# A change to a kernel

A Trainium2 kernel in Tile. Each change is traced through the code before it is run; then its result is given, and at the end why.

## The inputs

From the reference program:

~~~python
D_MODEL = 1024
BATCH = 1
SEQ = 256
DEPTH = 2
RW_HEADS = 8
RW_HEAD_DIM = 64
RW_WIDTH = RW_HEADS * RW_HEAD_DIM
RW_DECAY_LORA = 64
RW_AAA_LORA = 64
RW_VRES_LORA = 32
RW_GATE_LORA = 160
RW_SPLITS = (RW_WIDTH, RW_WIDTH, RW_WIDTH, RW_DECAY_LORA, RW_AAA_LORA, RW_GATE_LORA)
RW_COLS = 3 * RW_WIDTH + RW_DECAY_LORA + RW_AAA_LORA + RW_GATE_LORA
GN_EPS = 64e-5
SSD_HEADS = 16
SSD_HEAD_DIM = 64
SSD_WIDTH = SSD_HEADS * SSD_HEAD_DIM
SSD_GROUPS = 4
SSD_STATE = 128
SSD_CONV = 4
SSD_CHUNK = 128
SSD_XBC = SSD_WIDTH + 2 * SSD_GROUPS * SSD_STATE
SSD_SPLITS = (SSD_WIDTH, SSD_XBC, SSD_HEADS)
SSD_COLS = SSD_WIDTH + SSD_XBC + SSD_HEADS
FOX_HEADS = 8
FOX_HEAD_DIM = 64
FOX_WIDTH = FOX_HEADS * FOX_HEAD_DIM
FOX_BLOCK = 128
FOX_SPLITS = (FOX_WIDTH, FOX_WIDTH, FOX_WIDTH, FOX_HEADS)
FOX_COLS = 3 * FOX_WIDTH + FOX_HEADS
N_BRANCH = 3
GATE_COLS = N_BRANCH * D_MODEL
IN_SPLITS = (RW_COLS, SSD_COLS, FOX_COLS, GATE_COLS)
FFN_DENSE = 2816
N_EXPERTS = 8
TOP_K = 2
~~~

The reference program's inputs, by name, type and shape:

~~~text
x: float32 [1, 256, 1024]
c: float32 [1, 1024]
ada_w: float32 [2, 1024, 6144]
ada_b: float32 [2, 6144]
norm_mix: float32 [2, 1024]
norm_ffn: float32 [2, 1024]
w_in: float32 [2, 1024, 9528]
rw_mu: float32 [2, 1824]
rw_w0: float32 [2, 512]
rw_w_up: float32 [2, 64, 512]
rw_a0: float32 [2, 512]
rw_a_up: float32 [2, 64, 512]
rw_g_up: float32 [2, 160, 512]
rw_k_k: float32 [2, 512]
rw_k_a: float32 [2, 512]
rw_r_k: float32 [2, 8, 64]
rw_lnx_w: float32 [2, 512]
rw_lnx_b: float32 [2, 512]
rw_v0: float32 [1, 512]
rw_v_down: float32 [1, 1024, 32]
rw_v_up: float32 [1, 32, 512]
ssd_conv_w: float32 [2, 4, 2048]
ssd_conv_b: float32 [2, 2048]
ssd_dt_bias: float32 [2, 16]
ssd_a_log: float32 [2, 16]
ssd_d: float32 [2, 16]
ssd_norm: float32 [2, 1024]
fox_f_bias: float32 [2, 8]
fox_q_gain: float32 [2, 64]
fox_k_gain: float32 [2, 64]
gate_b: float32 [2, 3072]
proj_rw: float32 [2, 512, 1024]
proj_ssd: float32 [2, 1024, 1024]
proj_fox: float32 [2, 512, 1024]
w_out: float32 [2, 1024, 1024]
ffn_w_gu: float32 [1, 1024, 5632]
ffn_w_down: float32 [1, 2816, 1024]
moe_router: float32 [1, 1024, 8]
moe_w_gu: float32 [1, 8, 1024, 7168]
moe_w_down: float32 [1, 8, 3584, 1024]
~~~

## The kernel

This version passes the check below. Parts that the changes do not touch are left out, as marked.

~~~python
import math
from contextlib import ExitStack
import concourse.bass as bass
import concourse.tile as tile
from concourse import mybir
from concourse._compat import with_exitstack
F32 = mybir.dt.float32
F32R = mybir.dt.float32r
BF16 = mybir.dt.bfloat16
I32 = mybir.dt.int32
U8 = mybir.dt.uint8
AF = mybir.ActivationFunctionType
ALU = mybir.AluOpType
AX = mybir.AxisListType.X
PSUM = bass.MemoryType.PSUM
P = 128
T = 256
D = 1024
KD = D // P
EPS = 1e-6
GN_EPS = 64e-5
KAPPA = 0.5 * math.exp(-0.5)
RW = 512
SSD_OFF = 1824
XBC_OFF = SSD_OFF + 1024
FOX_OFF = XBC_OFF + 2048
FOX_W = 1560
GATE_OFF = FOX_OFF + FOX_W
FFN = 2816
EXPERTS = 8
FFE = 3584
ATANH_TERMS = 8
NSPLIT = 4
NUNIT = 16
NSSD = 7
@with_exitstack
def trunk(
    ctx: ExitStack, tc: tile.TileContext,
    x, c, ada_w, ada_b, norm_mix, norm_ffn, w_in, rw_mu, rw_w0, rw_w_up, rw_a0, rw_a_up,
    rw_g_up, rw_k_k, rw_k_a, rw_r_k, rw_lnx_w, rw_lnx_b, rw_v0, rw_v_down, rw_v_up,
    ssd_conv_w, ssd_conv_b, ssd_dt_bias, ssd_a_log, ssd_d, ssd_norm,
    fox_f_bias, fox_q_gain, fox_k_gain, gate_b, proj_rw, proj_ssd, proj_fox, w_out,
    ffn_w_gu, ffn_w_down, moe_router, moe_w_gu, moe_w_down, out, dbg=None, stop=None,
):
    nc = tc.nc
    pe, act, dve, pool = nc.tensor, nc.scalar, nc.vector, nc.gpsimd
    cst = ctx.enter_context(tc.tile_pool(name="cst", bufs=1))
    per = ctx.enter_context(tc.tile_pool(name="per", bufs=1))
    psum = ctx.enter_context(tc.tile_pool(name="psum", bufs=1, space=PSUM))
    serial = [0]
    def nm(s):
        serial[0] += 1
        return f"{s}_{serial[0]}"
    def dump(name, ap):
        if dbg and name in dbg:
            nc.sync.dma_start(dbg[name], ap if ap.dtype == F32 else ap.bitcast(F32))
    def const(name, shape, dtype=F32):
        return cst.tile(shape, dtype, name=name, tag=name)
    def keep(tag, shape, dtype=F32, bufs=1):
        return per.tile(shape, dtype, name=nm(tag), tag=tag, bufs=bufs)
    def small(cols, key="", bufs=4):
        return per.tile([P, cols], F32, name=nm("sm"), tag=f"sm{key}{cols}", bufs=bufs)
    def dbank():
        return psum.tile([P, 512], F32, name=nm("pd"), tag="pd", bufs=2)
    def mbank():
        return psum.tile([P, 512], F32, name=nm("pm"), tag="pm", bufs=4)
    def sbank():
        return psum.tile([P, 512], F32, name=nm("ps"), tag="ps", bufs=2)
    ident = const("ident", [P, P])
    pool.memset(ident, 0.0)
    pool.affine_select(out=ident, in_=ident, compare_op=ALU.not_equal, fill=1.0, base=0,
                       pattern=[[-1, P]], channel_multiplier=1)
    ones = const("ones", [P, P])
    pool.memset(ones, 1.0)
    mhalf = const("mhalf", [P, 64])
    pool.memset(mhalf, -0.5)
    wstack = ctx.enter_context(ExitStack())
    stage = [wstack.enter_context(tc.tile_pool(name="wts", bufs=1)), 3, NSPLIT, 512]
    def mm(o, lhsT, rhs, start=True, stop=True):
        pe.matmul(o, lhsT, rhs, start=start, stop=stop)
    def mm3(o, a, b, start, stop):
        mm(o, a[0], b[0], start, False)
        mm(o, a[0], b[1], False, False)
        mm(o, a[1], b[0], False, stop)
    def transpose(o, i, n=P):
        pe.transpose(o, i, ident[:n, :n])
    def rsq(dst, src):
        pool.tensor_tensor(dst, src, mhalf[:src.shape[0], :src.shape[1]], op=ALU.pow)
    def raw_piece(k, w):
        raw = stage[0].tile([P, 2048], F32, name=nm("raw"), tag="raw", bufs=stage[1])
        return raw[:, :k * w].rearrange("p (k w) -> p k w", k=k)
    def load_raw(src, k, w):
        v = raw_piece(k, w)
        nc.sync.dma_start(v, src)
        return v
    def split_part(raw):
        k, w = raw.shape[1:]
        hi, lo = [stage[0].tile([P, stage[3]], F32R, name=nm(n), tag=n, bufs=stage[2])[:, :k * w].rearrange("p (k w) -> p k w", k=k)
                  for n in ("hi", "lo")]
        act.activation(hi, raw, AF.Copy)
        dve.tensor_sub(lo, raw, hi.bitcast(F32))
        return hi, lo
    def rows(src, r0, n, w0, w):
        return src[r0:r0 + n, w0:w0 + w].rearrange("(k p) w -> p k w", p=P)
    class Scope:
        def __init__(self, name, stack):
            self.pool = stack.enter_context(tc.tile_pool(name=name, bufs=1))
        def __call__(self, tag, shape, dtype=F32, bufs=1):
            return self.pool.tile(shape, dtype, name=nm(tag), tag=tag, bufs=bufs)
    def unit(mx, a, b, dtype=F32):
        return mx("u", [P, a, b], dtype, bufs=NUNIT)
    xr = keep("xr", [P, 2, D])
# ... lines 113 to 131 left out
    def mod_put(l, part, half, ps):
        o = part * 8 + half * 4
        return dve.tensor_tensor(mods[l][part][:, half * 4:half * 4 + 4], ps, adab[l][:, o:o + 4], op=ALU.add)
    mod_raw, mod_late = [], []
    def mod_load(sc, deep):
        l, part, half = mod_queue.pop(0)
        c0 = part * D + half * 512
        raws = []
        for k0 in range(0, KD, 1 if deep else 2):
            if deep:
                raw = sc("u", [P, 1, 512], bufs=NUNIT)
            else:
                raw = sc("araw", [P, 2, 512], bufs=2)
            nc.gpsimd.dma_start(raw, rows(ada_w[l], k0 * P, raw.shape[1] * P, c0, 512))
            raws += [raw[:, i, :] for i in range(raw.shape[1])]
        mod_raw.append((raws, (l, part, half)))
    def mod_add(sc, raws, key):
        for kt, raw in enumerate(raws):
            if kt == 0:
                acc = sc("u", [P, 512], bufs=NUNIT) if sc is mx else sc("macc", [P, 512], bufs=2)
                dve.tensor_scalar_mul(acc, raw, silc[:, kt:kt + 1])
            else:
                dve.scalar_tensor_tensor(acc, raw, silc[:, kt:kt + 1], acc, op0=ALU.mult, op1=ALU.add)
        mod_late.append((acc, *key))
    def mod_finish():
        if mod_late:
            acc, l, part, half = mod_late.pop(0)
            ps = dbank()
            for j in range(4):
                mm(ps[:, j:j + 1], acc[:, j * P:(j + 1) * P], ones[:, 0:1])
            mod_put(l, part, half, ps[:, 0:4])
    def mod_half_pe(mx, l, part, half):
        ps = mbank()
        for kg in range(2):
            raw = load_raw(rows(ada_w[l], kg * 512, 512, part * D + half * 512, 512), 4, 512)
            for q in range(4):
                mm(ps[32 * q:32 * q + 32, :], silc[:, 4 * kg + q:4 * kg + q + 1].broadcast_to([P, 32]), raw[:, q, :], kg == 0, kg == 1)
        acc = mx("u", [P, 512], bufs=NUNIT)
        act.activation(acc, ps, AF.Copy, scale=1.0 / 32)
        ps = dbank()
        for j in range(4):
            mm(ps[:, j:j + 1], acc[:, j * P:(j + 1) * P], ones[:, 0:1])
        return mod_put(l, part, half, ps[:, 0:4])
    stack = ExitStack()
    mx = Scope("mix0", stack)
# ... lines 177 to 181 left out
    NMIX, NFFN, SNORM, CONVB, GATEB, QG, KG = 47, 55, 63, 71, 87, 111, 112
    CONVW = 0
    def load_params(l):
        queues = [nc.scalar, nc.gpsimd] if l == 0 else [nc.gpsimd]
        def dm(o, i):
            queues.append(queues.pop(0))
            queues[-1].dma_start(o, i)
        pr = keep("h32", [P, P], bufs=2)
        pool.memset(pr, 0.0)
        def put(at, vec, n):
            dm(pr[at:at + n, :], vec.rearrange("(r f) -> r f", f=P))
# ... lines 193 to 198 left out
        dm(pr[RK:RK + 4, :], rw_r_k[l].rearrange("(j h) f -> j (h f)", h=2))
        put(LNW, rw_lnx_w[l], 4)
        put(LNB, rw_lnx_b[l], 4)
        if l > 0:
            put(V0, rw_v0[l - 1], 4)
        put(NMIX, norm_mix[l], 8)
        put(NFFN, norm_ffn[l], 8)
        put(SNORM, ssd_norm[l], 8)
        put(CONVB, ssd_conv_b[l], 16)
        put(GATEB, gate_b[l], 24)
        for h in range(2):
            dm(pr[QG:QG + 1, h * 64:h * 64 + 64], fox_q_gain[l:l + 1, :])
            dm(pr[KG:KG + 1, h * 64:h * 64 + 64], fox_k_gain[l:l + 1, :])
        pb = keep("h32", [P, P], bufs=2)
        pool.memset(pb, 0.0)
        dm(pb[CONVW:CONVW + 64, :], ssd_conv_w[l].rearrange("k (r f) -> (k r) f", f=P))
        pp = keep("pp", [P, P])
        pph = keep("pph", [P, P])
        pq = keep("pq", [P, P])
        pqh = keep("pqh", [P, P])
        ps = mbank()
        transpose(ps[:, 0:P], pr)
        transpose(ps[:, P:2 * P], pb)
        act.activation(pp, ps[:, 0:P], AF.Copy)
        act.activation(pq, ps[:, P:2 * P], AF.Copy)
        dve.tensor_scalar_mul(pph, pp, 0.5)
        dve.tensor_scalar_mul(pqh, pq, 0.5)
        omu = keep("omu", [P, 15])
        dve.tensor_scalar(omu, pp[:, MU:MU + 15], -1.0, 1.0, op0=ALU.mult, op1=ALU.add)
        c2 = keep("c2", [P, 4])
        dve.tensor_scalar(c2, pph[:, KA:KA + 4], -1.0, 1.0, op0=ALU.mult, op1=ALU.add)
        hrow = keep("hrow", [P, 56])
        dm(hrow[:, 0:16], ssd_dt_bias[l].partition_broadcast(P))
        dm(hrow[:, 16:24], fox_f_bias[l].partition_broadcast(P))
        dm(hrow[:, 24:40], ssd_a_log[l].partition_broadcast(P))
        dm(hrow[:, 40:56], ssd_d[l].partition_broadcast(P))
        aneg = keep("aneg", [P, 16])
        act.activation(aneg, hrow[:, 24:40], AF.Exp)
        dve.tensor_scalar_mul(aneg, aneg, -1.0)
        dcol = keep("dcol", [P, 8])
        dv = hrow[:, 40:56].rearrange("p (j h) -> p j h", h=2)
        for h in range(2):
            dve.tensor_copy(dcol[h * 64:h * 64 + 64, :], dv[h * 64:h * 64 + 64, :, h])
        qg = keep("qg", [P, 2])
        pool.memset(qg, 1.0)
        dve.tensor_scalar(qg[0:64, 0:1], pp[0:64, QG:QG + 1], 0.125, None, op0=ALU.mult)
        dve.tensor_copy(qg[0:64, 1:2], pp[0:64, KG:KG + 1])
        return dict(pp=pp, pph=pph, pq=pq, pqh=pqh, omu=omu, c2=c2, hrow=hrow, aneg=aneg, dcol=dcol, qg=qg)
    def load_lora(l):
        wau = keep("wau", [P, RW])
        nc.gpsimd.dma_start(wau[0:64, :], rw_w_up[l])
        nc.gpsimd.dma_start(wau[64:128, :], rw_a_up[l])
        gu0 = keep("gu0", [P, RW])
        nc.gpsimd.dma_start(gu0, rw_g_up[l, 0:128, :])
        gu1 = keep("gu1", [32, RW])
        nc.gpsimd.dma_start(gu1, rw_g_up[l, 128:160, :])
        return wau, gu0, gu1
    mod_queue = [(l, p, h) for l, parts in ((0, (2, 4, 3, 5)), (1, (1, 0, 2, 4, 3, 5))) for p in parts for h in range(2)]
    def mod_next(sc, deep=False):
        mod_finish()
        if deep and mod_raw:
            mod_add(sc, *mod_raw.pop(0))
        if mod_queue:
            mod_load(sc, deep)
        if not deep and mod_raw:
            mod_add(sc, *mod_raw.pop(0))
    def mod_flush(sc):
        while mod_raw:
            mod_add(sc, *mod_raw.pop(0))
        while mod_late:
            mod_finish()
    def mod_row(dgs, l, part, scale, row):
        for half in range(2):
            dg = dgs()
            m = mods[l][part][:, half * 4:half * 4 + 4]
            dve.tensor_tensor(dg, ident.unsqueeze(1).broadcast_to([P, 4, P]), m.unsqueeze(2).broadcast_to([P, 4, P]), op=ALU.mult)
            ps = dbank()
            mm(ps, ones, dg.rearrange("p a b -> p (a b)"))
            act.activation(row[half], ps, AF.Copy, scale=scale)
    def mod_affine(l, p_scale, p_shift, gain):
        a = keep(f"ma{p_scale}", [P, KD])
        dve.scalar_tensor_tensor(a, mods[l][p_scale], 1.0, gain, op0=ALU.add, op1=ALU.mult)
        return a, mods[l][p_shift]
    def xnorm(xn):
        ss = small(2)
        for t in range(2):
            act.activation(xn[:, t, :], xr[:, t, :], AF.Square, accum_out=ss[:, t:t + 1])
        dve.tensor_scalar(ss, ss, 1.0 / D, EPS, op0=ALU.mult, op1=ALU.add)
        rs = small(2)
        rsq(rs, ss)
        for t in range(2):
            dve.tensor_scalar_mul(xn[:, t, :], xr[:, t, :], rs[:, t:t + 1])
        return xn
    def affine_split(ps, a, b, hi, lo):
        w = ps.shape[-1]
        h32 = keep("h32", [P, T], bufs=2)[:, :w]
        dve.tensor_scalar(h32, ps, a, b, op0=ALU.mult, op1=ALU.add)
        act.activation(hi, h32, AF.Copy)
        dve.tensor_sub(lo, h32, hi.bitcast(F32))
    def norm_cols(aff, xn):
        xnorm(xn)
        for k2 in range(KD // 2):
            ps = mbank()
            for k in range(2):
                for t in range(2):
                    transpose(ps[:, k * T + t * P:k * T + (t + 1) * P], xn[:, t, (2 * k2 + k) * P:(2 * k2 + k + 1) * P])
            for k in range(2):
                kt = 2 * k2 + k
                affine_split(ps[:, k * T:(k + 1) * T], aff[0][:, kt:kt + 1], aff[1][:, kt:kt + 1], hh[:, kt, :], hl[:, kt, :])
    def accumulate(o, raw, y):
        kin, w = raw.shape[1:]
        step = min(kin, stage[3] // w)
        for k0 in range(0, kin, step):
            hi, lo = split_part(raw[:, k0:k0 + step, :])
            for k in range(step):
                kt = k0 + k
                mm3(o, (hi[:, k, :], lo[:, k, :]), (y[0][:, kt, :], y[1][:, kt, :]), kt == 0, kt == kin - 1)
    def stationary(raw, n, evac):
        ps = dbank()
        for q in range(0, n, P):
            m = min(P, n - q)
            o = ps[:m, q * 2:q * 2 + T]
            accumulate(o, raw[:, :, q:q + m], (hh, hl))
            evac(q // P, o)
    def project_cols(wsrc, c0, n, evac):
        for p0 in range(0, n, 256):
            w = min(256, n - p0)
            stationary(load_raw(rows(wsrc, 0, D, c0 + p0, w), KD, w), w, lambda i, ps: evac(p0 // P + i, ps))
    def project_rows(wsrc, c0, y):
        raw = load_raw(rows(wsrc, 0, D, c0, 256), KD, 256)
        ps = [dbank()[:, :256], sbank()[:, :256]]
        for kg in range(4):
            hi, lo = split_part(raw[:, 2 * kg:2 * kg + 2, :])
            for t in range(2):
                tb = slice(t * P, (t + 1) * P)
                for k in range(2):
                    kt = 2 * kg + k
                    mm3(ps[t], (y[0][:, kt, tb], y[1][:, kt, tb]), (hi[:, k, :], lo[:, k, :]), kt == 0, kt == KD - 1)
        return ps
    def split(src, hi, lo):
        act.activation(hi, src, AF.Copy)
        dve.tensor_sub(lo, src, hi.bitcast(F32))
# ... lines 341 to 363 left out
    def pair(a, b):
        return keep(a, [P, KD, T], F32R), keep(b, [P, KD, T], F32R)
    def hblock(hb):
        return slice(hb * 64, hb * 64 + 64)
# ... lines 368 to 385 left out
        def shift(dst, ps, i):
            m = ps.shape[0]
            act.activation(dst, ps, AF.Copy, scale=omu[:m, i:i + 1])
            dve.scalar_tensor_tensor(dst[:, 1:T], ps[:, 0:T - 1], pp[:m, MU + i:MU + i + 1], dst[:, 1:T], op0=ALU.mult, op1=ALU.add)
# ... lines 390 to 404 left out
    def rwkv_half(mx, l, prm, lora, jp, shift, wa, gl, vd, vup, y):
        pp, pph, c2 = prm["pp"], prm["pph"], prm["c2"]
        wau, gu0, gu1 = lora
        J = range(2)
        u = lambda: unit(mx, 2, T)
        col = lambda a, base, jj: a[:, base + 2 * jp + jj:base + 2 * jp + jj + 1]
        k, r = u(), u()
# ... lines 412 to 432 left out
        L = u()
# ... lines 434 to 459 left out
        rsq(rs, ss)
        rx = unit(mx, 2, 256)
        dve.tensor_copy(rx.rearrange("p t (h f) -> p (t h) f", f=64), rs.unsqueeze(2).broadcast_to([P, 8, 64]))
        ps = mbank().rearrange("p (j t) -> p j t", j=2)
# ... lines 464 to 482 left out
        for jj in J:
            dve.scalar_tensor_tensor(rk[:, jj, :], r[:, jj, :], col(pp, RK, jj), kn[:, jj, :], op0=ALU.mult, op1=ALU.mult)
        vrow, brow = unit(mx, 2, 256), unit(mx, 2, 256)
        ps = mbank().rearrange("p (c f) -> p c f", c=2)
        for ch in range(2):
# ... lines 488 to 495 left out
        s0 = mx("s0", [P, 2, 64])
        yrow = unit(mx, 2, 256)
        bc4 = lambda a: a.unsqueeze(1).broadcast_to([P, 4, P])
        heads = [(q // 2, hblock(q % 2), slice(q * 64, q * 64 + 64)) for q in range(4)]
# ... lines 500 to 507 left out
                    ps = mbank()
                    hp = hblock(hb)
                    for jj in J:
                        mm(ps[:, jj * 256:jj * 256 + 256], src[hp, jj, cs], ar[jj][hp, ch, :, :])
                    dve.copy_predicated(dst.rearrange("p (j b) m t -> p j b (m t)", b=2)[:, :, hb],
                                        mmask.rearrange("p m t -> p (m t)").unsqueeze(1).broadcast_to([P, 2, 2 * P]),
                                        ps.rearrange("p (q m) -> p q m", q=2))
            mbs.append(mats[:, 0])
            mks.append(mats[:, 1])
        for ch in range(2):
            tm, um = unit(mx, 4, P), unit(mx, 4, P)
            tms.append(tm)
            ums.append(um)
            pool.tensor_copy(tm, bc4(ident))
            pool.tensor_copy(um, bc4(ident))
            dve.copy_predicated(um, bc4(ztmask[0]), mbs[ch][:, :, 0, :])
            py = four()
            for q in range(4):
                transpose(py[:, q, :], mbs[ch][:, q, 0, :])
            dve.copy_predicated(tm, bc4(zmask[0]), py)
        for lv in range(1, 6):
            yas = []
            for ch in range(2):
                py = four()
                for q in range(4):
                    mm(py[:, q, :], mbs[ch][:, q, 0, :], tms[ch][:, q, :])
                yas.append(unit(mx, 4, P))
                act.activation(yas[ch], py, AF.Copy)
            for ch in range(2):
                pz = four()
                for q in range(4):
                    mm(pz[:, q, :], ums[ch][:, q, :], yas[ch][:, q, :])
                dve.copy_predicated(tms[ch], bc4(zmask[lv]), pz)
            for ch in range(2):
                pz = four()
                for q in range(4):
                    transpose(pz[:, q, :], tms[ch][:, q, :])
                act.activation(ums[ch], pz, AF.Copy)
        h0, h1 = slice(0, 64), slice(64, 128)
        for ch in range(2):
            py = mbank()[:, :256].rearrange("p (q t) -> p q t", q=4)
            for q in range(4):
                mm(py[h1, q, :], mbs[ch][:, q, 0, h1], tms[ch][:, q, h0])
            ya = unit(mx, 4, 64)
            act.activation(ya[h1], py[h1], AF.Copy)
            pz = mbank()[:, :256].rearrange("p (q t) -> p q t", q=4)
            for q in range(4):
                mm(pz[h0, q, :], ya[h1, q, :], ums[ch][h1, q, h1])
            act.activation(ums[ch][h0, :, h1], pz[h0], AF.Copy)
        for ch in range(2):
            mb, mk, um = mbs[ch], mks[ch], ums[ch]
            pb = [mbank().rearrange("p (q f) -> p q f", f=64) for _ in range(2)]
            halves = lambda a, i: a.rearrange("p (j b) f -> p j b f", b=2)[:, :, i]
            for q, (jj, hp, f) in enumerate(heads):
                o = pb[q % 2][:, jj, :]
                mm(o, mk[:, q, 0, :], vrow[:, ch, f], True, ch == 0)
                if ch == 1:
                    mm(o, ar[jj][hp, 1, 0, :], s0[hp, jj, :], False, True)
            rr = mx("rr", [P, 4, 64])
            for hb in range(2):
                act.activation(halves(rr, hb), pb[hb][:, 0:2, :], AF.Copy)
            psa = mbank().rearrange("p (q f) -> p q f", f=64)
            for q in range(4):
                mm(psa[:, q, :], um[:, q, :], rr[:, q, :])
            sa = mx("sa", [P, 4, 64])
            act.activation(sa, psa[:, 0:4, :], AF.Copy)
            for q, (jj, hp, f) in enumerate(heads):
                o = pb[q % 2][:, 2 + jj, :]
                mm(o, mb[:, q, 1, :], sa[:, q, :], True, False)
                mm(o, mk[:, q, 1, :], vrow[:, ch, f], False, ch == 0)
                if ch == 1:
                    mm(o, ar[jj][hp, 1, 1, :], s0[hp, jj, :], False, True)
            for hb in range(2):
                act.activation(halves(yrow[:, ch, :].rearrange("p (q f) -> p q f", f=64), hb), pb[hb][:, 2:4, :], AF.Copy)
            if ch == 0:
                pst = mbank().rearrange("p (q f) -> p q f", f=64)
                for q, (jj, hp, f) in enumerate(heads):
                    mm(pst[hp, jj, :], brow[:, 0, f], sa[:, q, :], True, False)
                    mm(pst[hp, jj, :], brow[:, 1, f], vrow[:, 0, f], False, True)
                dve.tensor_tensor(s0, pst[:, 0:2, :], dec0.unsqueeze(2).broadcast_to([P, 2, 64]), op=ALU.mult)
        yg = yrow.rearrange("p c (h f) -> p (c h) f", f=64)
        mean, var, rs = small(8, "r"), small(8, "r"), small(8, "r")
        dve.tensor_reduce(mean, yg, AX, ALU.add)
        dve.tensor_scalar_mul(mean, mean, 1.0 / 64)
        bc8 = lambda a: a.unsqueeze(2).broadcast_to([P, 8, 64])
        dve.tensor_tensor(yg, yg, bc8(mean), op=ALU.subtract)
        sq = unit(mx, 8, 64)
        act.activation(sq, yg, AF.Square)
        dve.tensor_reduce(var, sq, AX, ALU.add)
        dve.tensor_scalar(var, var, 1.0 / 64, GN_EPS, op0=ALU.mult, op1=ALU.add)
        rsq(rs, var)
        dve.tensor_tensor(yg, yg, bc8(rs), op=ALU.mult)
        yt = u()
        for jj in J:
            j = 2 * jp + jj
            js = slice(j * P, (j + 1) * P)
            ps = mbank()
            for ch in range(2):
                transpose(ps[:, ch * P:(ch + 1) * P], yrow[:, ch, jj * P:(jj + 1) * P])
            act.activation(yt[:, jj, :], ps[:, :T], AF.Identity, scale=col(pp, LNW, jj), bias=col(pp, LNB, jj))
            mm(ps[:, T:], bones, rk[:, jj, :])
            bo = mx("t1", [P, T], bufs=2)
            dve.tensor_mul(bo, ps[:, T:], v[:, jj, :])
            dve.tensor_add(yt[:, jj, :], yt[:, jj, :], bo)
            pg = mbank()[:, :T]
            mm(pg, gu0[:, js], gl[:, 0, :], True, False)
            mm(pg, gu1[:, js], gl[0:32, 1, :], False, True)
            dve.tensor_mul(yt[:, jj, :], yt[:, jj, :], pg)
        jh = slice(2 * jp, 2 * jp + 2)
        split(yt, y[:, 0, jh, :], y[:, 1, jh, :])
        dump(f"yrw{l}{jp}", yt)
    def ssd(mx, l, prm, dtr):
        hrow, aneg = prm["hrow"], prm["aneg"]
        dtx, dta, nac = small(32, "s", 10), small(32, "s", 10), small(32, "s", 10)
        c2h = "p (c h) -> p c h"
        dve.tensor_tensor(dtx.rearrange(c2h, c=2), dtr[:, :, 0:16], hrow[:, 0:16].unsqueeze(1).broadcast_to([P, 2, 16]), op=ALU.add)
        dt = softplus(dtx, 32, "s")
        dve.tensor_tensor(dta.rearrange(c2h, c=2), dt.rearrange(c2h, c=2), aneg.unsqueeze(1).broadcast_to([P, 2, 16]), op=ALU.mult)
        ps = sbank()
        mm(ps[:, 0:32], uincl, dta)
        mm(ps[:, 32:48], ones, dta[:, 0:16])
        dve.tensor_scalar_mul(nac, ps[:, 0:32], -1.0)
        dte = small(16, "s")
        dve.tensor_tensor(dte, ps[:, 32:48], nac[:, 0:16], op=ALU.add)
        act.activation(dte, dte, AF.Exp)
        yh = mx("ysh", [P, KD, T], F32R)
        yl = mx("ysl", [P, KD, T], F32R)
        return [yh, yl], lambda g: ssd_group(mx, l, prm, g, dt, dta, nac, dte, yh, yl)
    def ssd_group(mx, l, prm, g, dt, dta, nac, dte, yh, yl):
# ... lines 637 to 640 left out
        def conv(q, ps):
            i = tiles[q]
            cu = mx("cu", [P, T], bufs=2)
            act.activation(cu, ps, AF.Identity, scale=pqh[:, CONVW + 48 + i:CONVW + 49 + i], bias=pph[:, CONVB + i:CONVB + i + 1])
            for s in range(1, 4):
                w = CONVW + 16 * (3 - s) + i
                dve.scalar_tensor_tensor(cu[:, s:T], ps[:, 0:T - s], pqh[:, w:w + 1], cu[:, s:T], op0=ALU.mult, op1=ALU.add)
            th = mx("zt", [P, T], bufs=2)
            act.activation(th, cu, AF.Tanh)
            dve.scalar_tensor_tensor(xb[:, q, :], th, 1.0, cu, op0=ALU.add, op1=ALU.mult)
# ... lines 651 to 666 left out
        brow, prev = sb[:, 0, :], sb[:, 1:3, :].rearrange("p a b -> p (a b)")
        sc = sv(4, P)
        cb, xe = sc[:, 0:2, :], sc[:, 2:4, :].rearrange("p a b -> p (a b)")
        ps = sbank().rearrange("p (a b) -> p a b", a=4)
        for ch in range(2):
# ... lines 672 to 682 left out
        for ch in range(2):
# ... lines 684 to 693 left out
            psd = seg()
            mm(psd.rearrange("p e t -> p (e t)"), identb, nmt.rearrange("p e t -> p (e t)"), True, False)
            for e in range(4):
                mm(psd[:, e, :], hc(dta, ch)[:, e:e + 1].broadcast_to([P, P]), uincl, False, e == 3)
            wm = sv(4, P)
            for e in range(4):
# ... lines 700 to 702 left out
            for e in range(4):
                o = py[hblock(e % 2), (e // 2) * P:(e // 2) * P + P]
                f = slice(e * 64, e * 64 + 64)
                mm(o, xdt[:, ch, f], wm[:, e, :], True, ch == 0)
                if ch == 1:
                    mm(o, prev[:, f], ce[:, e, :], False, True)
            for q in range(2):
                dve.scalar_tensor_tensor(y1[:, q, cs], xb[:, q, cs], dcol[:, 2 * g + q:2 * g + q + 1], py[:, q * P:(q + 1) * P], op0=ALU.mult, op1=ALU.add)
        def gate(i, ps):
            zt = mx("zt", [P, T], bufs=2)
            act.activation(zt, ps, AF.Tanh, scale=0.5)
            dve.scalar_tensor_tensor(zt, zt, 1.0, ps, op0=ALU.add, op1=ALU.mult)
            dve.scalar_tensor_tensor(y1[:, i, :], y1[:, i, :], 0.5, zt, op0=ALU.mult, op1=ALU.mult)
# ... lines 716 to 733 left out
    def fox(mx, l, prm, dtr):
        hrow, qg = prm["hrow"], prm["qg"]
        fx = small(16, "f", 10)
        dve.tensor_tensor(fx.rearrange("p (c h) -> p c h", c=2), dtr[:, :, 16:24], hrow[:, 16:24].unsqueeze(1).broadcast_to([P, 2, 8]), op=ALU.add)
        dve.tensor_scalar_mul(fx, fx, -1.0)
        nlf = softplus(fx, 16, "f")
        y = mx("b8", [P, 2, 4, T], F32R, bufs=3)
        return [y[:, 0], y[:, 1]], lambda hf: fox_half(mx, l, qg, nlf, hf, y)
    def fox_half(mx, l, qg, nlf, hf, y):
        qkv = []
        ss, rs = small(16, "f", 10), small(16, "f", 10)
        for g in range(3):
            ps = project_rows(w_in[l], FOX_OFF + 16 + g * 512 + hf * 256, (hh, hl))
            o = unit(mx, 2, 256)
            for t in range(2):
                act.activation(o[:, t, :], ps[t], AF.Copy)
            if g < 2:
                sq = unit(mx, 2, 256)
                act.activation(sq, o, AF.Square)
                dve.tensor_reduce(ss[:, g * 8:g * 8 + 8], sq.rearrange("p t (h f) -> p (t h) f", f=64), AX, ALU.add)
# ... lines 754 to 759 left out
        for jj in range(2):
            j = 2 * hf + jj
            ka, qa = unit(mx, 2, T), unit(mx, 2, T)
            pool.memset(qa[64:65], 1.0)
            for e in range(2):
                h = 2 * j + e
                f = slice((2 * jj + e) * 64, (2 * jj + e) * 64 + 64)
                ps = mbank()
                for t in range(2):
                    transpose(ps[0:64, t * P:(t + 1) * P], qkv[1][:, t, f])
                    transpose(ps[0:64, T + t * P:T + (t + 1) * P], qkv[0][:, t, f])
                mm(ps[64:65, 0:P], nlf[:, h:h + 1], uincl)
                mm(ps[64:65, P:2 * P], nlf[:, 8 + h:9 + h], uincl, True, False)
                mm(ps[64:65, P:2 * P], nlf[:, h:h + 1], ones, False, True)
                act.activation(ka[0:65, e, :], ps[0:65, 0:T], AF.Copy, scale=qg[0:65, 1:2])
                act.activation(qa[0:64, e, :], ps[0:64, T:], AF.Copy, scale=qg[0:64, 0:1])
            po = mbank()[:, :T]
            for t in range(2):
                n = P * (t + 1)
                psc = mbank().rearrange("p (e k) -> p e k", e=2)
                for e in range(2):
                    mm(psc[:, e, :n], qa[0:65, e, t * P:(t + 1) * P], ka[0:65, e, :n], True, False)
                    mm(psc[:, e, t * P:n], identb, nmq, False, True)
                nmx, sm, rc = small(2, "f", 9), small(2, "f", 9), small(2, "f", 9)
                dve.tensor_reduce(nmx, psc[:, :, :n], AX, ALU.max, negate=True)
                pr = unit(mx, 2, T)
                for e in range(2):
                    act.activation(pr[:, e, :n], psc[:, e, :n], AF.Exp, bias=nmx[:, e:e + 1], accum_out=sm[:, e:e + 1])
                dve.reciprocal(rc, sm)
                dve.tensor_tensor(pr[:, :, :n], pr[:, :, :n], rc.unsqueeze(2).broadcast_to([P, 2, n]), op=ALU.mult)
                pt = mbank().rearrange("p (e s q) -> p e s q", e=2, s=2)
                for e in range(2):
                    for s in range(t + 1):
                        transpose(pt[:, e, s, :], pr[:, e, s * P:(s + 1) * P])
                pts = mx("u", [P, 2, 2, P], bufs=NUNIT)
                act.activation(pts[:, :, :t + 1, :], pt[:, :, :t + 1, :], AF.Copy)
                for e in range(2):
                    f = slice((2 * jj + e) * 64, (2 * jj + e) * 64 + 64)
                    for s in range(t + 1):
                        mm(po[hblock(e), t * P:(t + 1) * P], qkv[2][:, s, f], pts[:, e, s, :], s == 0, s == t)
            act.activation(y[:, 0, j, :], po, AF.Copy)
            dve.tensor_sub(y[:, 1, j, :], po, y[:, 0, j, :].bitcast(F32))
    def merge(mx, l, prm, b, merged, y, wp, kin):
        for q in range(4):
            graw = load_raw(rows(w_in[l], 0, D, GATE_OFF + b * D + q * 256, 256), KD, 256)
            praw = load_raw(rows(wp, 0, kin * P, q * 256, 256), kin, 256)
            for o in range(2):
                jo = 2 * q + o
                oc = slice(o * P, (o + 1) * P)
                ps = dbank()
                accumulate(ps[:, :T], graw[:, :, oc], (hh, hl))
                gt = mx("gt", [P, T], bufs=2)
                act.activation(gt, ps[:, :T], AF.Tanh, scale=0.5, bias=prm["pph"][:, GATEB + b * 8 + jo:GATEB + b * 8 + jo + 1])
                accumulate(ps[:, T:], praw[:, :, oc], y)
                if b == 0:
                    dve.scalar_tensor_tensor(merged[:, jo, :], gt, 1.0, ps[:, T:], op0=ALU.add, op1=ALU.mult)
                else:
                    dve.scalar_tensor_tensor(gt, gt, 1.0, ps[:, T:], op0=ALU.add, op1=ALU.mult)
                    dve.tensor_add(merged[:, jo, :], merged[:, jo, :], gt)
            if l == 0 and b > 0:
                mod_next(mx, True)
    def project_out(mx, l, merged, gm, mh, ml):
        for j in range(0, KD, 2):
            split(merged[:, j:j + 2, :], mh[:, j:j + 2, :], ml[:, j:j + 2, :])
        for q in range(4):
            qs = slice((q % 2) * 256, (q % 2) * 256 + 256)
            ps = project_rows(w_out[l], q * 256, (mh, ml))
            tmp = unit(mx, 2, 256)
            for t in range(2):
                dve.tensor_tensor(tmp[:, t, :], ps[t], gm[q // 2][:, qs], op=ALU.mult)
            xq = xr[:, :, q * 256:(q + 1) * 256]
            dve.tensor_add(xq, xq, tmp)
    def ffn(ff, w_gu, w_down, gf):
        acc = [mbank() for _ in range(4)]
        steps = FFN // 256
        def up(s):
            ps = []
            for side in range(2):
                raw = load_raw(rows(w_gu, 0, D, side * FFN + s * 256, 256), KD, 256)
                b = (dbank, sbank)[side]()
                for o in range(2):
                    accumulate(b[:, o * T:(o + 1) * T], raw[:, :, o * P:(o + 1) * P], (hh, hl))
                ps.append(b)
            a = ff("fa", [P, 512], bufs=2)
            act.activation(a, ps[0], AF.Silu)
            dve.tensor_mul(a, a, ps[1])
            ah = ff("fah", [P, 2, T], F32R, bufs=2)
            al = ff("fal", [P, 2, T], F32R, bufs=2)
            split(a, ah.rearrange("p k t -> p (k t)"), al.rearrange("p k t -> p (k t)"))
            return ah, al
        def down(s, ah, al):
            raw = load_raw(rows(w_down, s * 256, 256, 0, D), 2, D)
            for k in range(2):
                for hf in range(2):
                    hi, lo = split_part(raw[:, k:k + 1, hf * 512:hf * 512 + 512])
                    for t in range(2):
                        tb = slice(t * P, (t + 1) * P)
                        mm3(acc[2 * t + hf], (ah[:, k, tb], al[:, k, tb]), (hi[:, 0, :], lo[:, 0, :]),
                            s == 0 and k == 0, s == steps - 1 and k == 1)
        a = up(0)
        for s in range(steps):
            nxt = up(s + 1) if s + 1 < steps else None
            down(s, *a)
            a = nxt
            mod_next(ff)
            if s == 0:
                mod_row(lambda: ff("dg", [P, 4, P]), 0, 5, 1.0, [gf[:, 0:512], gf[:, 512:D]])
        for t in range(2):
            for hf in range(2):
                hs = slice(hf * 512, hf * 512 + 512)
                tmp = ff("otmp", [P, 512], bufs=2)
                dve.tensor_mul(tmp, acc[2 * t + hf], gf[:, hs])
                dve.tensor_add(xr[:, t, hs], xr[:, t, hs], tmp)
    def moe(ff, xn, aff, router, w_gu, w_down, gf):
        rt = ff("rt", [P, KD, EXPERTS])
        nc.gpsimd.dma_start(rt, router.rearrange("(k p) e -> p k e", p=P))
        ps = mbank()
        for t in range(2):
            tb = slice(t * P, (t + 1) * P)
            o = ps[:, t * 8:t * 8 + 8]
            for kt in range(KD):
                mm(o, hh[:, kt, tb].bitcast(F32), rt[:, kt, :], kt == 0, False)
                mm(o, hl[:, kt, tb].bitcast(F32), rt[:, kt, :], False, kt == KD - 1)
        lg = ff("lg", [P, 2, 8])
        act.activation(lg.rearrange("p t e -> p (t e)"), ps[:, :16], AF.Copy)
        tri = ff("tri", [P, 8, 8])
        pool.affine_select(out=tri, in_=ones[:, 0:64].rearrange("p (a b) -> p a b", a=8), compare_op=ALU.is_gt, fill=0.0, base=0,
                           pattern=[[1, 8], [-1, 8]], channel_multiplier=0)
        iota = ff("iota", [P, P])
        iotai = ff("iotai", [P, P], I32)
        pool.iota(iotai, pattern=[[1, P]], base=0, channel_multiplier=0)
        dve.tensor_copy(iota, iotai)
        lge = lg.rearrange("p t e -> p (t e)").unsqueeze(2).broadcast_to([P, 16, 8])
        gt = ff("gtc", [P, 2, 8, 8])
        ge = ff("gec", [P, 2, 8, 8])
        for t in range(2):
            other = lg[:, t, :].unsqueeze(1).broadcast_to([P, 8, 8])
            mine = lg[:, t, :].unsqueeze(2).broadcast_to([P, 8, 8])
            dve.tensor_tensor(gt[:, t], other, mine, op=ALU.is_gt)
            dve.tensor_tensor(ge[:, t], other, mine, op=ALU.is_equal)
            dve.tensor_tensor(ge[:, t], ge[:, t], tri, op=ALU.mult)
        fl = "p t a b -> p (t a) b"
        dve.tensor_add(gt.rearrange(fl), gt.rearrange(fl), ge.rearrange(fl))
        sel = ff("sel", [P, 2, 8])
        self_ = sel.rearrange("p t e -> p (t e)")
        dve.tensor_reduce(self_, gt.rearrange(fl), AX, ALU.add)
        dve.tensor_scalar(self_, self_, 2.0, None, op0=ALU.is_lt)
        nmx, sm = small(2), small(2)
        dve.tensor_reduce(nmx, lg, AX, ALU.max, negate=True)
        comb = ff("comb", [P, 2, 8])
        for t in range(2):
            act.activation(comb[:, t, :], lg[:, t, :], AF.Exp, bias=nmx[:, t:t + 1])
        dve.tensor_mul(comb, comb, sel)
        dve.tensor_reduce(sm, comb, AX, ALU.add)
        dve.reciprocal(sm, sm)
        dve.tensor_tensor(comb, comb, sm.unsqueeze(2).broadcast_to([P, 2, 8]), op=ALU.mult)
        dump("comb", comb)
        ps = mbank()
        mm(ps[:, 0:8], ustr, sel[:, 0, :])
        mm(ps[:, 8:16], ustr, sel[:, 1, :], True, False)
        mm(ps[:, 8:16], ones, sel[:, 0, :], False, True)
        mm(ps[:, 16:24], ones, sel[:, 0, :], True, False)
        mm(ps[:, 16:24], ones, sel[:, 1, :], False, True)
        pos = ff("pos", [P, 2, 8])
        dve.tensor_copy(pos.rearrange("p t e -> p (t e)"), ps[:, 0:16])
# ... lines 925 to 969 left out
        def down(e, s, a, py):
            pt = sbank()
            for k in range(4):
                transpose(pt[:, k * P:(k + 1) * P], a[:, k * P:(k + 1) * P])
            ah = ff("fah", [P, 4, P], F32R, bufs=2)
            al = ff("fal", [P, 4, P], F32R, bufs=2)
            act.activation(ah.rearrange("p k t -> p (k t)"), pt, AF.Copy)
            dve.tensor_sub(al.rearrange("p k t -> p (k t)"), pt, ah.rearrange("p k t -> p (k t)").bitcast(F32))
            for k2 in range(2):
                hi, lo = split_part(load_raw(rows(w_down[e], s * 512 + k2 * 256, 256, 0, D), 2, D))
                for k in range(2):
                    kt = 2 * k2 + k
                    for hf in range(2):
                        hs = slice(hf * 512, hf * 512 + 512)
                        mm3(py[hf], (ah[:, kt, :], al[:, kt, :]), (hi[:, k, hs], lo[:, k, hs]), s == 0 and kt == 0, s == steps - 1 and kt == 3)
        def scatter(py, slt, sw):
            for hf in range(2):
                hs = slice(hf * 512, hf * 512 + 512)
                yw = ff("yw", [P, 512], bufs=2)
                act.activation(yw, py[hf], AF.Copy, scale=sw)
                for t in range(2):
                    po = sbank()
                    mm(po, slt[:, t, :], yw)
                    dve.tensor_add(facc[:, t, hs], facc[:, t, hs], po)
        steps = FFE // 512
        def experts(again=False):
            got = {0: gather(0)}
            pend = None
            for e in range(EXPERTS):
                for s in range(steps):
# ... lines 1000 to 1002 left out
                    if s == 0:
                        py = [dbank() for _ in range(2)]
                    if s == 2 and e == 0 and not again:
                        mod_row(lambda: ff("dg", [P, 4, P]), 1, 5, 1.0, [gf[:, 0:512], gf[:, 512:D]])
                    if s == 3 and e + 1 < EXPERTS:
                        got[e + 1] = gather(e + 1)
                    pend = (e, s, a, py, got[e])
            finish(*pend)
        def finish(e, s, a, py, g):
            down(e, s, a, py)
            if s == steps - 1:
                scatter(py, *g[2:])
        experts()
        if stop != "noover":
            over = nc.values_load(mosti[0:1, 0:1], min_val=0, max_val=T)
            with tc.If(over > P):
                dve.tensor_scalar_add(pos, pos, -float(P))
                experts(True)
        for t in range(2):
            dve.tensor_mul(facc[:, t, :], facc[:, t, :], gf)
# ... lines 1023 to 1026 left out
    for l in range(2):
# ... lines 1028 to 1033 left out
        with stack:
            norm_cols(mod_affine(l, 1, 0, prm["pp"][:, NMIX:NMIX + 8]), mx("b8", [P, 2, D], bufs=3))
            dump(f"hh{l}", hh)
            if l == 0:
                with tc.issue_after(first_dve.ins):
# ... lines 1039 to 1042 left out
                                       pattern=[[1, P]], channel_multiplier=-1)
                    ustr = const("ustr", [P, P])
                    pool.affine_select(out=ustr, in_=ones, compare_op=ALU.is_gt, fill=0.0, base=0,
                                       pattern=[[1, P]], channel_multiplier=-1)
                    lstr = const("lstr", [P, P])
                    pool.affine_select(out=lstr, in_=ones, compare_op=ALU.is_gt, fill=0.0, base=0,
                                       pattern=[[-1, P]], channel_multiplier=1)
                    mmask = const("mmask", [P, 2, P], U8)
                    dve.tensor_copy(mmask[:, 0, :], ustr)
                    dve.tensor_copy(mmask[:, 1, :], uincl)
                    nmt = const("nmt", [P, 4, P], BF16)
                    nmq = const("nmq", [P, P], BF16)
                    for i in range(4):
                        dve.tensor_scalar(nmt[:, i, :], lstr, -1e30, None, op0=ALU.mult)
                    dve.tensor_scalar(nmq, ustr, -1e30, None, op0=ALU.mult)
                    headsel = const("headsel", [P, 2])
                    pool.memset(headsel, 0.0)
                    pool.memset(headsel[0:64, 0:1], 1.0)
                    pool.memset(headsel[64:128, 1:2], 1.0)
                    bones = const("bones", [P, P])
                    pool.memset(bones, 0.0)
                    pool.memset(bones[0:64, 0:64], 1.0)
                    pool.memset(bones[64:128, 64:128], 1.0)
                    rmask = const("rmask", [P, 4, P], BF16)
                    pool.memset(rmask, 1.0)
                    pool.memset(rmask[:, :, 0:1], 0.0)
                    zmask, ztmask = [], []
                    prev = ident
                    for lv in range(7):
                        m2 = 2 << lv
                        nb = P // m2
                        same = unit(mx, 1, P)[:, 0, :]
                        if nb > 1:
                            ind = unit(mx, 1, P)[:, 0, :]
                            pool.affine_select(out=ind[:nb], in_=ones[:nb], compare_op=ALU.is_ge, fill=0.0, base=0,
                                               pattern=[[1, P]], channel_multiplier=-m2)
                            pool.affine_select(out=ind[:nb], in_=ind[:nb], compare_op=ALU.is_ge, fill=0.0, base=m2 - 1,
                                               pattern=[[-1, P]], channel_multiplier=m2)
                            ps = mbank()
                            pe.matmul(ps[:, :P], ind[:nb], ind[:nb], start=True, stop=True)
                            dve.tensor_copy(same, ps[:, :P])
                        else:
                            dve.tensor_copy(same, ones)
                        diff = unit(mx, 1, P)[:, 0, :]
                        dve.tensor_sub(diff, same, prev)
                        zm = const(f"zm{lv}", [P, P], U8)
                        ztm = const(f"ztm{lv}", [P, P], U8)
                        dve.tensor_mul(zm, diff, lstr)
                        dve.tensor_mul(ztm, diff, ustr)
                        zmask.append(zm)
                        ztmask.append(ztm)
                        prev = same
            dtr = small_cols(l, mx)
            y_rw, rw = rwkv(mx, l, prm, lora)
            rw(0)
            y_ssd, sd = ssd(mx, l, prm, dtr)
            for g in range(2):
                sd(g)
                mod_next(mx)
            rw(1)
            for g in range(2, 4):
                sd(g)
                mod_next(mx)
            merged = mx("b8", [P, KD, T], bufs=3)
            y_fox, fx = fox(mx, l, prm, dtr)
            fx(0)
            merge(mx, l, prm, 0, merged, y_rw, proj_rw[l], 4)
            fx(1)
            merge(mx, l, prm, 1, merged, y_ssd, proj_ssd[l], 8)
            mod_finish()
            gm = [mx("u", [P, 512], bufs=NUNIT) for _ in range(2)]
            mod_row(lambda: unit(mx, 4, P), l, 2, 0.5, gm)
            merge(mx, l, prm, 2, merged, y_fox, proj_fox[l], 4)
            dump(f"merged{l}", merged)
            hh, hl = pair("hh", "hl")
            mod_flush(mx)
            project_out(mx, l, merged, gm, hh, hl)
        dump(f"xm{l}", xr)
        with ExitStack() as stack:
            if l == 1:
                wstack.close()
            ff = Scope(f"ff{l}", stack)
            if l == 1:
                stage = [ff.pool, 6, 3, 2048]
            aff = mod_affine(l, 4, 3, prm["pp"][:, NFFN:NFFN + 8])
            hh, hl = pair("hh", "hl")
            gf = ff("gf", [P, D])
            xn = ff("xn", [P, 2, D])
            norm_cols(aff, xn)
            if l == 0:
                ffn(ff, ffn_w_gu[0], ffn_w_down[0], gf)
                dump("x1", xr)
                hh, hl = pair("hh", "hl")
            else:
                moe(ff, xn, aff, moe_router[0], moe_w_gu[0], moe_w_down[0], gf)
_INS = ['x', 'c', 'ada_w', 'ada_b', 'norm_mix', 'norm_ffn', 'w_in', 'rw_mu', 'rw_w0', 'rw_w_up', 'rw_a0', 'rw_a_up',
        'rw_g_up', 'rw_k_k', 'rw_k_a', 'rw_r_k', 'rw_lnx_w', 'rw_lnx_b', 'rw_v0', 'rw_v_down', 'rw_v_up',
        'ssd_conv_w', 'ssd_conv_b', 'ssd_dt_bias', 'ssd_a_log', 'ssd_d', 'ssd_norm',
        'fox_f_bias', 'fox_q_gain', 'fox_k_gain', 'gate_b', 'proj_rw', 'proj_ssd', 'proj_fox', 'w_out',
        'ffn_w_gu', 'ffn_w_down', 'moe_router', 'moe_w_gu', 'moe_w_down']
_OUTS = [((1, T, D), 'float32')]
def kernel(**inputs):
    import numpy as _np
    import concourse.bacc as _bacc
    import concourse.tile as _tile
    from concourse import mybir as _mybir
    from concourse.bass_utils import run_bass_kernel_spmd as _run
    nc = _bacc.Bacc("TRN2", target_bir_lowering=False, num_devices=1)
    arrays, args = {}, []
    for name in _INS:
        a = _np.ascontiguousarray(inputs[name])
        arrays[f"in_{name}_dram"] = a
        args.append(nc.dram_tensor(f"in_{name}_dram", a.shape, _mybir.dt.from_np(a.dtype), kind="ExternalInput").ap())
    for i, (shape, dtype) in enumerate(_OUTS):
        dt = _mybir.dt.from_np(_np.dtype(dtype))
        args.append(nc.dram_tensor(f"out_{i}_dram", shape, dt, kind="ExternalOutput").ap())
    with _tile.TileContext(nc) as tc:
        trunk(tc, *args)
    r = _run(nc, [arrays], core_ids=[0])
    got = tuple(r.results[0][f"out_{i}_dram"] for i in range(len(_OUTS)))
    return got[0]
~~~

## The check

Each version is built for the chip and then run in the instruction-level simulator with its race detector on. The run must end, and the outputs must be finite and agree with the reference within bounds. A version can fail by a data race, a semaphore race, a deadlock, NaN or inf, wrong values, a read of memory that it has not written, or a refusal by the build. The simulator fills memory that was never written with NaN and refuses most reads of bytes that still belong to an earlier tile. Tile gives a tile its slot at its first write; tiles of one tag take their slots in the order in which the code first writes them, while other ready work may be reordered; a deadlock over slots is found when the kernel is built.

## Change 1, to the kernel above

~~~diff
--- before.py
+++ after.py
@@ -33,6 +33,7 @@
 NSPLIT = 4
 NUNIT = 16
 NSSD = 7
+MOD_LEFT = (14, 0)
 @with_exitstack
 def trunk(
     ctx: ExitStack, tc: tile.TileContext,
@@ -254,11 +255,11 @@
         nc.gpsimd.dma_start(gu1, rw_g_up[l, 128:160, :])
         return wau, gu0, gu1
     mod_queue = [(l, p, h) for l, parts in ((0, (2, 4, 3, 5)), (1, (1, 0, 2, 4, 3, 5))) for p in parts for h in range(2)]
-    def mod_next(sc, deep=False):
+    def mod_next(sc, left, deep=False):
         mod_finish()
         if deep and mod_raw:
             mod_add(sc, *mod_raw.pop(0))
-        if mod_queue:
+        if len(mod_queue) > left:
             mod_load(sc, deep)
         if not deep and mod_raw:
             mod_add(sc, *mod_raw.pop(0))
@@ -563,13 +564,13 @@
                 mm(o, mk[:, q, 0, :], vrow[:, ch, f], True, ch == 0)
                 if ch == 1:
                     mm(o, ar[jj][hp, 1, 0, :], s0[hp, jj, :], False, True)
-            rr = mx("rr", [P, 4, 64])
+            rr = unit(mx, 4, 64)
             for hb in range(2):
                 act.activation(halves(rr, hb), pb[hb][:, 0:2, :], AF.Copy)
             psa = mbank().rearrange("p (q f) -> p q f", f=64)
             for q in range(4):
                 mm(psa[:, q, :], um[:, q, :], rr[:, q, :])
-            sa = mx("sa", [P, 4, 64])
+            sa = unit(mx, 4, 64)
             act.activation(sa, psa[:, 0:4, :], AF.Copy)
             for q, (jj, hp, f) in enumerate(heads):
                 o = pb[q % 2][:, 2 + jj, :]
@@ -816,8 +817,8 @@
                 else:
                     dve.scalar_tensor_tensor(gt, gt, 1.0, ps[:, T:], op0=ALU.add, op1=ALU.mult)
                     dve.tensor_add(merged[:, jo, :], merged[:, jo, :], gt)
-            if l == 0 and b > 0:
-                mod_next(mx, True)
+            if b > 0:
+                mod_next(mx, MOD_LEFT[l], True)
     def project_out(mx, l, merged, gm, mh, ml):
         for j in range(0, KD, 2):
             split(merged[:, j:j + 2, :], mh[:, j:j + 2, :], ml[:, j:j + 2, :])
@@ -861,8 +862,8 @@
             nxt = up(s + 1) if s + 1 < steps else None
             down(s, *a)
             a = nxt
-            mod_next(ff)
-            if s == 0:
+            mod_next(ff, 8)
+            if s == 3:
                 mod_row(lambda: ff("dg", [P, 4, P]), 0, 5, 1.0, [gf[:, 0:512], gf[:, 512:D]])
         for t in range(2):
             for hf in range(2):
@@ -1098,11 +1099,11 @@
             y_ssd, sd = ssd(mx, l, prm, dtr)
             for g in range(2):
                 sd(g)
-                mod_next(mx)
+                mod_next(mx, 0)
             rw(1)
             for g in range(2, 4):
                 sd(g)
-                mod_next(mx)
+                mod_next(mx, 0)
             merged = mx("b8", [P, KD, T], bufs=3)
             y_fox, fx = fox(mx, l, prm, dtr)
             fx(0)
~~~

### Trace

1. The diff, hunk by hunk.
 - `MOD_LEFT = (14, 0)`: a per-layer floor for the queue length.
 - `mod_next(sc, left, deep=False)`: loads only while `len(mod_queue) > left`.
 - `rr` and `sa` move from their own tags (1 KiB each) to tag `u`, which has 16 slots of 2 KiB.
 - `merge`: `mod_next(mx, MOD_LEFT[l], True)` now also runs for l = 1.
 - `ffn`: `mod_next(ff, 8)`, and `mod_row(..., 0, 5, ...)` moves from s == 0 to s == 3.
 - The four calls after `sd(g)` pass left = 0.

2. Arguments. The printed calls are two after `sd(g)`, one in `merge` and one in `ffn`, and all are updated. `mod_next(mx, MOD_LEFT[l], True)` binds left and deep positionally. No old-style call is printed.

3. Queue length. `mod_queue` holds 4 parts × 2 halves for layer 0 and 6 × 2 for layer 1, so 20 entries. Four ssd calls in layer 0 take (0,2,0), (0,2,1), (0,4,0), (0,4,1) and leave 16. Each of these calls loads and adds at once, and the next call finishes it. After the fourth call `mod_late` holds (0,4,1).

4. Layer 0, merge b = 1, left 14.
 - Call 1: finishes (0,4,1), then 16 > 14 loads (0,3,0).
 - Call 2: adds (0,3,0), then 15 > 14 loads (0,3,1).
 - Call 3: finishes (0,3,0), adds (0,3,1); 14 > 14 is false.
 - Call 4: finishes (0,3,1).
 Part 2 is therefore complete before `mod_row(lambda: unit(mx, 4, P), l, 2, 0.5, gm)`, and parts 4 and 3 before `mod_affine(l, 4, 3, ...)` in the FFN. Merge b = 2 does nothing, and `mod_flush` finds both lists empty.

5. FFN, left 8. The queue starts at 14.
 - s = 0: loads and adds (0,5,0).
 - s = 1: finishes it, loads and adds (0,5,1).
 - s = 2: finishes (0,5,1), loads (1,1,0).
 - s = 3, 4, 5: load (1,1,1), (1,0,0), (1,0,1); the length is then 8.
 - s = 6: finishes (1,0,1). s = 7 to 10: nothing.
 Could `mod_row` read an unwritten `mods[0][5]`? At the old s == 0 it would. At s == 3 it follows the finish of (0,5,1) at s = 2, so both halves are written. `gf` is then read only after the step loop, by `dve.tensor_mul(tmp, acc[2 * t + hf], gf[:, hs])`.

6. PSUM at s == 3. `acc` holds all four `pm` banks. `mod_row` and `mod_finish` take `pd` banks only. `up(4)` has been coded by then with one `pd` and one `ps` bank, and its Silu and multiply, also coded already, release them. So `mod_row` gets a `pd` bank without anything that depends on it in return.

7. Layer 1 start. `mod_affine(l, 1, 0, ...)` reads parts 1 and 0 of layer 1, finished by s = 6 of the FFN. The remaining 8 entries are parts 2, 4, 3, 5.

8. Layer 1 mixing.
 - The ssd calls load (1,2,0), (1,2,1), (1,4,0), (1,4,1).
 - Merge b = 1, call 1: finishes (1,4,1), loads (1,3,0).
 - Call 2: adds (1,3,0), loads (1,3,1).
 - Call 3: finishes (1,3,0), adds (1,3,1), loads (1,5,0).
 - Call 4: finishes (1,3,1), adds (1,5,0), loads (1,5,1).
 - The explicit `mod_finish()` puts (1,5,0). `mod_row` for part 2 reads finished data.
 - Merge b = 2, call 1 adds (1,5,1); call 2 finishes it.
 The moe's `mod_affine(l, 4, 3, ...)` and its `mod_row(..., 1, 5, ...)` at e = 0, s = 2 come later, so every part is written first. Nothing is left over for a closed pool.

9. Do the operands of these late loads still exist? `silc`, `adab[1]` and `mods[1]` are made in left-out lines. The old FFN used them for layer 1 after mix0 had closed, so they are not in mix0. Whether one shares a tag that layer 1 rewrites is not printed.

10. `acc = sc("u", ...) if sc is mx else sc("macc", ...)`: `mx` is the trunk's variable. Its layer-1 assignment falls in left-out lines. If rebound in `trunk`, the closure sees the new scope and `acc` takes `u`; otherwise it takes `macc`. Either gives valid storage, apart from space.

11. Slots of `araw`. `mod_load` writes four tiles into two slots before `mod_add` is coded. Does the third DMA deadlock? It needs tile one's release, and that comes from DVE reads in `mod_add`, which need only tile one and an `acc` slot. The Pool queue may stall, but those DVE instructions depend on nothing behind it. That closes.

12. Slots of `u` with `rr` and `sa`. Let X be the tiles live through the solve, `yrow` excluded since its first write is in the chunk loop. At a level the count is X + 2 `tms` + 2 `ums` + 2 `yas` = X + 6. In the chunk loop `tms` and `yas` are dead: their last reads are in the coded block before. There the count is X + 2 `ums` + `rr` + `sa` + `yrow` = X + 5. Chunk 0's `rr` can be released before chunk 1's `rr`: its last reads are the `psa` matmuls, coded earlier. `sa` of chunk 0 is last read in the `pst` matmuls, before chunk 1. So the move does not raise the peak.

13. One more held slot in layer 1: the `acc` from `sd(1)` stays in `mod_late` across `rw(1)`. In layer 0 that holding already exists at the same place, giving X + 7 at the levels against X + 6 in the chunk loop. Layer 1's value-residual lines are left out, so an extra tile of X there cannot be counted; by the time of the solve the printed reads need only `v`, `rk`, the rows and `ar`.

14. Deep loads in layer 1. Eight raw `u` tiles are held at `mod_row`, plus 2 `gm` and a `dg`: 11, within 16. At call 2 the previous eight are read by the coded `mod_add` before the next eight are written, so 8 + `acc` + arrivals recycle in order. `fx(1)` precedes the first deep load, and none of its `u` tiles is read after that load in the code.

15. Operands of `rr` and `sa`: fp32 SBUF tiles [P, 4, 64], 1 KiB inside a 2 KiB slot. `halves` splits axis 1 into (j b), 4 = 2 × 2. ScalarE writes all four entries through both `hb`, and `sa` in one write, before TensorE reads them. No unwritten byte is read.

16. Space. mix0 loses 2 KiB. mix1 gains `araw`, 2 × 4096 = 8192 bytes, and loses 2048. mix0 already carried `araw`, so mix1 approaches mix0's old size plus whatever is only in layer 1. Those tiles are left out and the total cannot be formed; the Trainium skill's SBUF page gives about 208 KiB usable per partition.

17. Weighing. Each modulation half is loaded, added and put before its first reader, and the slot peaks do not grow. The riskiest access is `mod_row` of part 5 at s == 3, closed by `mod_finish()` at s = 2. The remaining doubts are mix1's space and layer-1 `u` pressure in unseen lines. The forecast is a pass.

Verdict before the run: it passes the check (chance of passing: 82 in 100).

### Result

The version passed the check.

## Why change 1 passed

A near version read memory that it had not written, or went out of bounds:

~~~text
RuntimeError: Attempt to read data for sbuf tensor mod05_14_104 (id: 25) accessed memory that's uninitialized
~~~

From that version to this one:

~~~diff
--- before.py
+++ after.py
@@ -864,5 +864,5 @@
             a = nxt
             mod_next(ff, 8)
-            if s == 0:
+            if s == 3:
                 mod_row(lambda: ff("dg", [P, 4, P]), 0, 5, 1.0, [gf[:, 0:512], gf[:, 512:D]])
         for t in range(2):
~~~

The easiest place to break was the read of `mods[0][5]` by `mod_row` in `ffn`. The new floor `MOD_LEFT = (14, 0)` stops layer 0's merges at 14 queued halves, so (0,5,0) and (0,5,1) are still unloaded when `ffn` starts. In the passing kernel the merges had no floor: merge b = 1 put part 3 and loaded both halves of part 5, and the `mod_finish()` after it and merge b = 2 finished them before `ffn`, so `if s == 0:` was safe there.

Now s = 0 loads and adds (0,5,0), s = 1 finishes it and adds (0,5,1), and `mod_finish()` at s = 2 writes the second half. `if s == 3:` places the read after both writes; s == 2 would be the earliest valid trip, since `mod_next(ff, 8)` runs before the test.

The near version differs only in that line. At s == 0 only an accumulator exists and no `mod_put` of part 5 has run, so `mod_row` reads an unwritten tile. Its message names `mod05_14_104`, which fits layer 0, part 5.

The rule is that a tile's writer must be coded before its reader; the check refused this read of uninitialized bytes, as the message shows. Effect of the near version on a chip: not run.

The trace in hindsight. The forecast was right. Step 5 decided it: it counted the finishes trip by trip and said of the read that "At the old s == 0 it would" meet unwritten data, which the near version's run confirms. Recounting the queue (20, 16, 14, 8, 0), the eight raw tiles and the 8192 and 2048 bytes: the counts hold. Step 10 is false in its "otherwise it takes `macc`": the trunk passes its own `mx` to `mod_next` and `merge`, and `mod_add` reads that same variable, so `sc is mx` holds in layer 1's mixing however it is assigned, and `acc` takes `u`. Step 17's "the slot peaks do not grow" does not fit step 13, which counts one more held `u` slot in layer 1's `rw(1)`. Steps 9, 13 and 16 leaned on left-out lines: where `silc`, `adab` and `mods` live, layer 1's extra `u` tiles and mix1's total. The pass settles for the checker that space and slots suffice in mix1 and that no later write spoils those tiles.

To carry over. When a change throttles or delays a queue of deferred work, recount which loop trip finishes each item and confirm that every fixed-trip reader, like `mod_row` in `ffn`, comes after the write of its last half.
